# A change to a kernel

A Trainium2 kernel in raw Bass. Each change is traced through the code before it is run; then its result is given, and at the end why.

## The inputs

From the reference program:

~~~python
D_MODEL = 1024
BATCH = 1
SEQ = 2048
DEPTH = 1
DEC_BATCH = 1
DEC_SEQ = 32
PAST_LEN = 2048
CHUNK = 64
LEFT_CHUNKS = 8
BAND = (LEFT_CHUNKS + 1) * CHUNK
ATTN_WIDTH = D_MODEL // 2
N_HEADS = 8
HEAD_DIM = ATTN_WIDTH // N_HEADS
CONV_WIDTH = D_MODEL - ATTN_WIDTH
CONV_KERNEL = 31
REL_CLIP = 128
N_REL = 2 * REL_CLIP + 1
D_FF = -(-8 * D_MODEL // (3 * 256)) * 256
D_IN = 3 * ATTN_WIDTH + 2 * CONV_WIDTH
RMS_EPS = 1e-6
LN_EPS = 1e-5
NEG_INF = -1e30
kernel_name = "hymba_style_streaming_conformer_step"
_drawn_inputs = setup_inputs
def setup_inputs(seed: int = 0) -> dict:
    key = jax.random.key(seed)
    ks = jax.random.split(key, 20)
    f32 = jnp.float32
    nrm = lambda k, shape, scale: jax.random.normal(k, shape, f32) * scale
    w_past = min(LEFT_CHUNKS * CHUNK, PAST_LEN)
    return {
        "x_prompt": nrm(ks[0], (BATCH, SEQ, D_MODEL), 1.0),
        "x_sample": nrm(ks[1], (DEC_BATCH, DEC_SEQ, D_MODEL), 1.0),
        "cache_k": nrm(ks[2], (DEPTH, DEC_BATCH, w_past, N_HEADS, HEAD_DIM), 1.0),
        "cache_v": nrm(ks[3], (DEPTH, DEC_BATCH, w_past, N_HEADS, HEAD_DIM), 1.0),
        "state_conv": nrm(ks[4], (DEPTH, DEC_BATCH, CONV_KERNEL - 1, CONV_WIDTH), 1.0),
        "g_mix": 1.0 + nrm(ks[5], (DEPTH, D_MODEL), 0.02),
        "w_in": nrm(ks[6], (DEPTH, D_MODEL, D_IN), D_MODEL ** -0.5),
        "rel_table": nrm(ks[7], (DEPTH, N_HEADS, N_REL), 0.1),
        "w_dw": nrm(ks[8], (DEPTH, CONV_KERNEL, CONV_WIDTH), CONV_KERNEL ** -0.5),
        "b_dw": nrm(ks[9], (DEPTH, CONV_WIDTH), 0.02),
        "ln_g": 1.0 + nrm(ks[10], (DEPTH, CONV_WIDTH), 0.02),
        "ln_b": nrm(ks[11], (DEPTH, CONV_WIDTH), 0.02),
        "w_out": nrm(ks[12], (DEPTH, D_MODEL, D_MODEL), D_MODEL ** -0.5),
        "g_ffn": 1.0 + nrm(ks[13], (DEPTH, D_MODEL), 0.02),
        "w_gate": nrm(ks[14], (DEPTH, D_MODEL, D_FF), D_MODEL ** -0.5),
        "w_up": nrm(ks[15], (DEPTH, D_MODEL, D_FF), D_MODEL ** -0.5),
        "w_down": nrm(ks[16], (DEPTH, D_FF, D_MODEL), D_FF ** -0.5),
        "g_final": 1.0 + nrm(ks[17], (D_MODEL,), 0.02),
    }
def setup_inputs(seed=0):
    import zlib
    import numpy as np
    out = dict(_drawn_inputs(seed))
    spreads = {}
    factors = {'rel_table': 8.0,
     'b_dw': 3.404,
     'ln_g': 5.073,
     'ln_b': 6.289,
     'g_ffn': 3.922,
     'g_final': 2.865}
    for name, (base, spread) in spreads.items():
        noise = np.random.default_rng([zlib.crc32(name.encode()), seed]).standard_normal(out[name].shape)
        drawn = base * np.exp(spread * noise) if base else spread * noise
        out[name] = __import__('jax').numpy.asarray(drawn.astype(out[name].dtype))
    for name, factor in factors.items():
        out[name] = (out[name] * factor).astype(out[name].dtype)
    return out
~~~

## The kernel

This version passes the check below. Parts that the changes do not touch are left out, as marked.

~~~python
from contextlib import ExitStack
import concourse.bass as bass
from concourse import mybir
F32 = mybir.dt.float32
F32R = mybir.dt.float32r
ALU = mybir.AluOpType
ACT = mybir.ActivationFunctionType
AX_X = mybir.AxisListType.X
P = 128
D = 1024
KD = D // P
SEQ = 2048
TB = 512
NB = SEQ // TB
DEC = 32
W0 = TB + DEC
H = 8
HD = 64
AW = H * HD
FT = AW // P
CHUNK = 64
NPAIR = TB // P
BANDW = 640
FAR = 384
NEAR = BANDW - FAR
# ... lines 26 to 29 left out
F_CHUNKS = [8, 8, 6]
RMS_EPS = 1e-6
LN_EPS = 1e-5
NEG = -1e30
Q_SCALE = HD ** -0.5
U_IN, U_OUT = 20, 8
UNITS = U_IN + U_OUT + sum(2 * c + KD for c in F_CHUNKS)
C_GMIX, C_GFFN, C_GFIN = 0, 8, 16
C_BDW, C_LNG, C_LNB = 24, 28, 32
# ... lines 39 to 41 left out
C_ALL = C_PAST + FT * PAST
def unit_base(b, stage):
    u = UNITS * b
    if stage == "w_in":
        return u
    if stage == "w_out":
        return u + U_IN
    u += U_IN + U_OUT
    c = int(stage[-1])
    u += sum(2 * f + KD for f in F_CHUNKS[:c])
    return u if stage.startswith("gate_up") else u + 2 * F_CHUNKS[c]
def dve_evac_base(b, stage):
    return unit_base(b, stage) - (U_IN - 8) * (b + (stage != "w_in"))
def band_tiles(b, p):
    return [j for j in range(5) if b > 0 or p + j >= NPAIR]
def n_pairs(b):
    return NPAIR + (b == 0)
def build(nc, w_units, x_prompt, x_sample, cache_k, cache_v, consts, rel_near,
          y_prompt, y_sample, nk_prompt, nv_prompt, nc_prompt, nk_sample, nv_sample, nc_sample):
    ctx = ExitStack()
    with ctx:
        def sb(name, shape, dt=F32):
            return ctx.enter_context(nc.sbuf_tensor(name, shape, dt))
        def sem(name):
            return ctx.enter_context(nc.semaphore(name))
        x = sb("x", [P, KD, W0])
        kT = sb("kT", [P, FT, 2 * TB + DEC])
# ... lines 69 to 72 left out
        bias = sb("bias", [P, H, NEAR])
        cst = sb("cst", [P, C_ALL])
        rstd = sb("rstd", [P, W0])
        tmp = sb("tmp", [P, 2, W0])
        x_in = sb("x_in", [P, 2, D])
        ident = sb("ident", [P, P])
        ones_d = sb("ones_d", [P, P])
        ones_c = sb("ones_c", [P, P])
        mask_q = sb("mask_q", [P, P], F32R)
        mask_k = sb("mask_k", [P, CHUNK], F32R)
        tail = sb("tail", [P, FT, PAST])
        tail_s = sb("tail_s", [P, FT, PAST])
        small = sb("small", [P, 64])
        sums = sb("sums", [P, 2, 2, NPAIR + 1])
        inverse = sb("inverse", [P, NPAIR + 1])
        tick = sb("tick", [P, 2])
        at = [0]
        def reserve(name, n_bytes):
            at[0] = -(-nc.sbuf_base // 32) * 32
            sb(name, [P, n_bytes // 4 + 16])
# ... lines 93 to 103 left out
        a_hi = place("a_hi", [P, KD, W0], F32R)
        a_lo = place("a_lo", [P, KD, W0], F32R)
        pT = place("pT", [P, 2, BANDW], start=base)
        k_st1 = place("k_st1", [P, 2 * TB + DEC], F32R)
        q_hi1 = place("q_hi1", [P, 640], F32R)
        q_lo1 = place("q_lo1", [P, 640], F32R)
# ... lines 110 to 115 left out
        q_hi = place("q_hi", [P, 640], F32R)
        q_lo = place("q_lo", [P, 640], F32R)
        k_st = place("k_st", [P, 2 * TB + DEC], F32R)
        k_of, q_hi_of, q_lo_of = [k_st, k_st1], [q_hi, q_hi1], [q_lo, q_lo1]
# ... lines 120 to 128 left out
        bank = [ctx.enter_context(nc.psum_tensor(f"bank{i}", [P, 512], F32)) for i in range(8)]
        t_bank = [bank[4], bank[5]]
        far_bank, near_bank = bank[4], bank[5]
        o_bank = [bank[6], bank[7]]
        io_bank = [[bank[4], bank[5]], [bank[6], bank[7]]]
        w_landed = [sem(f"w_landed{i}") for i in range(4)]
        w_high = sem("w_high")
        w_split = sem("w_split")
        unit_done = sem("unit_done")
        dve_freed = sem("dve_freed")
        act_freed = sem("act_freed")
        st_pe, st_act, st_dve = sem("st_pe"), sem("st_act"), sem("st_dve")
        setup_pool, setup_dve = sem("setup_pool"), sem("setup_dve")
        small_in, cache_in = sem("small_in"), sem("cache_in")
        x_landed = [sem(f"x_landed{i}") for i in range(NPAIR + 1)]
        io_turned, io_act, io_dve = sem("io_turned"), sem("io_act"), sem("io_dve")
# ... lines 145 to 157 stand in the diff
        out_landed = [sem(f"out_landed{i}") for i in range(NPAIR + 1)]
        cache_out = sem("cache_out")
        cache_turned_pe, cache_turned = sem("cache_turned_pe"), sem("cache_turned")
        block = ctx.enter_context(nc.Block())
        def parts(b):
            return [(0, TB, False)] + ([(TB, W0, True)] if b == 0 else [])
# ... lines 164 to 170 left out
        def width(b):
            return W0 if b == 0 else TB
# ... lines 173 to 175 left out
        def pairs_before(b):
            return H * sum(n_pairs(i) for i in range(b))
        def far_pairs(b):
            return [p for p in range(n_pairs(b)) if p == NPAIR or band_tiles(b, p)[0] < 3]
        def fars_before(b, h, p):
            return (H * sum(len(far_pairs(i)) for i in range(b)) + h * len(far_pairs(b))
                    + sum(f < p for f in far_pairs(b)))
# ... lines 183 to 186 left out
        def squares_base(b, part):
            return 20 * b + {"conv": 0, "w_out": FT, "down": FT + KD}[part]
        def low_base(b, part):
            return 3 * KD * b + {"w_in": 0, "w_out": KD, "gate_up": 2 * KD}[part]
# ... lines 191 to 203 left out
        def pair_slot(b, h, p):
            return (h * n_pairs(b) + p) % 2
        def head_tile(i, h):
            return slice(i + h // 2, i + h // 2 + 1) if isinstance(i, int) else bass.ds(i + h // 2, 1)
# ... lines 208 to 231 left out
        def _(pool):
# ... lines 233 to 247 left out
            def split(i, js=range(4), first=False):
                for j in js:
# ... lines 250 to 253 left out
                    pool.tensor_scalar(w_hi[:, j % 2, :], w_raw[:, j, :], 1.0, 1.0,
                                       ALU.mult, ALU.mult).then_inc(w_high, 1)
                    pool.wait_ge(w_high, i * 4 + (j + 1))
                    pool.tensor_tensor(w_lo[:, j % 2, :], w_raw[:, j, :], w_hi[:, j % 2, :].bitcast(F32),
                                       ALU.subtract).then_inc(w_split, 1)
            def low_operands(b, i, h):
                r0, r1, par = HD * (h % 2), HD * (1 - h % 2), h % 2
                w, k1 = (W0, 2 * TB + DEC) if b == 0 else (TB, 2 * TB)
                hp = head_tile(i, h)
                qh = q[r0:r0 + HD, hp, 0:w].rearrange("p a n -> p (a n)")
                high = q_hi_of[par][r0:r0 + HD, 0:w].bitcast(F32)
                pool.wait_ge(qk_high, i * 2 + (H * b + h + 1))
                pool.tensor_tensor(tick[r0:r0 + 32, 1:2], tick[r0:r0 + 32, 0:1], tick[r0:r0 + 32, 0:1], ALU.add)
                for o in (0, HD):
                    pool.tensor_tensor(q_lo_of[par][o:o + HD, 0:w], qh, high, ALU.subtract)
                pool.tensor_tensor(k_of[par][r1:r1 + HD, 0:k1],
                                   kT[r0:r0 + HD, hp, 0:k1].rearrange("p a n -> p (a n)"),
                                   k_of[par][r0:r0 + HD, 0:k1].bitcast(F32), ALU.subtract).then_inc(qk_low, 1)
            QUADS, IN_QUADS = UNITS // 4, U_IN // 4
            for b in range(NB):
                if b == 0:
# ... lines 275 to 283 stand in the diff
                    low_operands(b, i, 3)
                pool.wait_ge(qk_low, H * (b + 1))
# ... lines 286 to 289 left out
        def _(pe):
            pe.wait_ge(setup_pool, 1)
            stage_no = [0]
            def enter():
                if stage_no[0]:
                    pe.wait_ge(st_act, stage_no[0])
                    pe.wait_ge(st_dve, stage_no[0])
# ... lines 297 to 307 stand in the diff
                                wh = w_hi[:, j % 2, k * P:(k + 1) * P]
                                wl = w_lo[:, j % 2, k * P:(k + 1) * P]
                                if j == 0 and c0 == 0:
                                    pe.wait_ge(ready, ready_base + k + 1)
                                pe.matmul(out, wh, hi[:, k, c0:c1], start=(k == 0), stop=False)
                                pe.matmul(out, wh, lo[:, k, c0:c1], start=False, stop=False)
# ... lines 314 to 320 stand in the diff
                    last = pe.matmul((sample if s else main)[:, 0:c1 - c0], ones[:, :], rstd[:, c0:c1],
                                     start=True, stop=True)
                return last
# ... lines 324 to 333 left out
            for b in range(NB):
# ... lines 335 to 343 left out
                for t in range(n_pairs(b)):
                    n_tok = tokens(t)
                    pe.wait_ge(x_landed[t], 16 * (b + 1) if t < NPAIR else 16)
                    for half in range(2):
# ... lines 348 to 352 left out
                                                input_tile(t)[0:n_tok, k * P:(k + 1) * P],
                                                ident[0:n_tok, 0:n_tok])
# ... lines 355 to 363 stand in the diff
                        pe.wait_ge(v_turned, FT * b + t - 1)
                    for n in range(NPAIR):
                        last = pe.transpose(t_bank[t % 2][:, n * P:(n + 1) * P], probs[:, t, n * P:(n + 1) * P],
                                            ident[:, :])
# ... lines 368 to 386 stand in the diff
                        c0 = TB
                    else:
                        c0 = p * P
                        runs = []
                        for j in band_tiles(b, p):
# ... lines 392 to 397 left out
                    for bk, o0, o1, key in runs:
# ... lines 399 to 401 left out
                        last = pe.matmul(bank[bk][:, o0:o1], q_lo_of[par][:, c0:c0 + P], kk, start=False,
                                         stop=not masked)
                        if masked:
                            last = pe.matmul(bank[bk][:, 0:CHUNK], mask_q[:, :], mask_k[:, :],
                                             start=False, stop=True)
                    last.then_inc(scores, 1)
# ... lines 408 to 414 stand in the diff
                        if tiles:
                            pe.wait_ge(copied, n + 1)
                            for j, keys in tiles:
# ... lines 418 to 426 stand in the diff
                        pe.wait_ge(far_copied, i * (2 * len(far_pairs(b))) + (fars_before(b, h, p) + 2))
                    pe.wait_ge(near_copied, pair + 2)
                    for j, keys in far + near:
                        tile = phys(b, p + j) if p < NPAIR else NPAIR + j
                        last = pe.matmul(o_bank[h % 2][:, p * HD:(p + 1) * HD],
                                         pT[0:keys, pair_slot(b, h, p), j * P:(j + 1) * P],
                                         v[0:keys, tile, bass.ds(i * P + h * HD, HD)],
                                         start=(j, keys) == (far + near)[0], stop=(j, keys) == near[-1])
                    if p == npair - 1:
                        last.then_inc(pv_done, 1)
                def step(i, h, first=False, ending=False, last=False):
                    for p in range(npair):
                        if p + 2 < npair:
                            score(i, h, p + 2)
                        elif not last:
# ... lines 442 to 452 stand in the diff
                if b in CUT:
                    enter()
                    first, n_tok, n_t = (2 * TB, DEC, 1) if b == 0 else ((b % 2) * TB, P, NPAIR)
# ... lines 456 to 478 left out
                pe.wait_ge(sq_used, 2 + squares_base(b, "w_out") + KD)
                column_sum(b, ones_d, bank[6], bank[7]).then_inc(summed, 1)
# ... lines 481 to 483 left out
                pe.wait_ge(sq_used, 2 + squares_base(b, "down") + KD)
# ... lines 485 to 489 left out
                for t in range(n_pairs(b)):
                    n_tok = tokens(t)
                    for half in range(2):
                        pe.wait_ge(x_gained, KD * b + 4 * half + 4)
# ... lines 494 to 501 left out
        def _(act):
            stage_no = [0]
# ... lines 504 to 511 stand in the diff
                    act.wait_ge(st_dve, stage_no[0])
            def leave():
                act.drain().then_inc(st_act, 1)
                stage_no[0] += 1
# ... lines 516 to 519 left out
            def input_norms(b):
                junk = tmp[:, :, :].rearrange("p a n -> p (a n)")[:, 0:D]
                done = sum(n_pairs(i) for i in range(b))
                for t in range(n_pairs(b)):
                    n = tokens(t)
                    act.wait_ge(x_landed[t], 16 * (b + 1) if t < NPAIR else 16)
                    act.activation(junk[0:n, :], input_tile(t)[0:n, :], ACT.Square,
                                   accum_out=small[0:n, 24 + t:25 + t]).then_inc(act_chain, 1)
# ... lines 528 to 530 left out
                act.activation(small[:, 24:28], small[:, 24:28], ACT.Sqrt, bias=RMS_EPS,
                               scale=1.0 / D).then_inc(col_root, 1)
            fetch(0)
            for t in range(FT):
                act.wait_ge(cache_turned_pe, t + 1)
                act.activation(kT[:, t, TB:2 * TB], t_bank[t % 2][:, :], ACT.Copy).then_inc(cache_turned, 1)
# ... lines 537 to 542 left out
            for b in range(NB):
                for t in range(n_pairs(b)):
                    n_tok = tokens(t)
                    act.wait_ge(io_turned, 2 * n_io + 1)
                    act.activation(x[:, 0:4, t * P:t * P + n_tok],
                                   io_bank[n_io % 2][0][:, :].rearrange("p (k n) -> p k n", k=4)[:, :, 0:n_tok],
                                   ACT.Copy).then_inc(io_act, 1)
                    n_io += 1
                def split_high(part):
                    for k in range(KD):
                        act.wait_ge(scaled, (2 * b + (part == "gate_up")) * KD + k + 1)
                        act.activation(a_hi[:, k, 0:width(b)], tmp[:, k % 2, 0:width(b)],
                                       ACT.Copy).then_inc(high_ready, 1)
                def root(main, sample, eps):
                    for c0, c1, s in parts(b):
                        last = act.activation(rstd[:, c0:c1], (sample if s else main)[:, 0:c1 - c0], ACT.Sqrt,
                                              bias=eps)
                    last.then_inc(root_ready, 1)
                split_high("w_in")
                u0 = unit_base(b, "w_in")
                for c in range(FT):
                    act.wait_ge(unit_done, u0 + 2 * c + 2)
                    if c >= 2:
                        act.wait_ge(dve_freed, 4 + dve_evac_base(b, "w_in") + 2 * (c - 1))
                    for c0, c1, group in halves_of(b):
# ... lines 568 to 574 stand in the diff
                            src = bank[group + t][:, off:off + c1 - c0]
                            if n == 0:
                                last = act.activation(q[:, t, c0:c1], src, ACT.Copy, scale=Q_SCALE)
# ... lines 578 to 582 left out
                        last.then_inc(act_freed, 1)
                for t in range(FT):
                    act.wait_ge(v_turned_pe, FT * b + t + 1)
                    if b == 0:
                        act.activation(v[0:DEC, 2 * NPAIR, t * P:(t + 1) * P],
                                       bank[6 + t % 2][0:DEC, 0:P], ACT.Copy)
                    c = (b % 2) * NPAIR
# ... lines 590 to 595 stand in the diff
                    act.wait_ge(centred, FT * b + k + 1)
                    act.wait_ge(sq_used, squares_base(b, "conv") + k + 1)
                    for c0, c1, s in parts(b):
                        last = act.activation(tmp[:, k % 2, c0:c1], y_part(k, c0, c1, s), ACT.Square)
# ... lines 600 to 624 stand in the diff
                    if p == NPAIR:
                        r, near1 = DEC, TB + DEC
                    else:
# ... lines 628 to 634 stand in the diff
                def copy_far(i, h, p):
                    if p in far_pairs(b):
                        act.wait_ge(far_turned, i * (2 * len(far_pairs(b))) + (fars_before(b, h, p) + 1))
# ... lines 638 to 643 stand in the diff
                        if p:
                            copy_far(i, h, p - 1)
                        elif not first:
# ... lines 647 to 654 stand in the diff
                if b in CUT:
                    enter()
                    n_tok, n_t = (DEC, 1) if b == 0 else (P, NPAIR)
                    nk, nv, ncv = (nk_sample, nv_sample, nc_sample) if b == 0 else (nk_prompt, nv_prompt, nc_prompt)
                    r0 = TB - DEC if b == 0 else 0
                    for t in range(n_t):
                        act.wait_ge(cache_turned_pe, cached + 1)
                        dst = rows[0:n_tok, t // 2, (t % 2) * AW:(t % 2 + 1) * AW]
                        act.activation(dst, t_bank[0][0:n_tok, :], ACT.Copy).then_inc(cache_turned, 1)
                        cached += 1
                        act.wait_ge(cache_turned, cached)
                        act.dma_start(nk[r0 + t * P:r0 + t * P + n_tok, :], dst).then_inc(cache_out, 16)
                    act.wait_ge(cache_turned_pe, cached + 1)
                    act.activation(rstd[0:PAST, 0:AW], t_bank[1][0:PAST, :], ACT.Copy).then_inc(cache_turned, 1)
                    cached += 1
                    act.wait_ge(cache_turned, cached)
                    act.dma_start(ncv, rstd[0:PAST, 0:AW]).then_inc(cache_out, 16)
                    if b == 0:
                        act.dma_start(nv[r0:r0 + DEC, :], v[0:DEC, 2 * NPAIR, :]).then_inc(cache_out, 16)
# ... lines 674 to 706 left out
                for c, nf in enumerate(F_CHUNKS):
                    u0 = unit_base(b, f"gate_up{c}")
# ... lines 709 to 733 left out
                for t in range(n_pairs(b)):
# ... lines 735 to 739 left out
                    act.activation(rows[0:n_tok, t % NPAIR, 0:512], io_bank[n_io % 2][0][0:n_tok, :], ACT.Copy,
                                   scale=small[0:n_tok, 32 + 2 * t:33 + 2 * t]).then_inc(io_act, 1)
# ... lines 742 to 749 left out
        def _(dve):
            stage_no = [0]
            made = [0]
            def link(ins, at=None, lag=0):
                ins.then_inc(chain, 1)
                made[0] += 1
                dve.wait_ge(chain, made[0] - lag if at is None else at + (made[0] - lag))
            def enter():
                if stage_no[0]:
                    dve.wait_ge(st_pe, stage_no[0])
                    dve.wait_ge(st_act, stage_no[0])
            def leave():
                dve.drain().then_inc(st_dve, 1)
                stage_no[0] += 1
# ... lines 764 to 769 stand in the diff
            dve.memset(small[:, 57:58], 0.0).then_inc(prod_low, 2)
            leave()
# ... lines 772 to 785 left out
            for b in range(NB):
# ... lines 787 to 829 left out
                def gate(c):
# ... lines 831 to 836 left out
                    last.then_inc(dve_freed, 2)
                def first_tap(c):
                    dve.tensor_scalar(y[:, c, 0:YWb], u[:, c, 0:YWb],
                                      cst[:, C_WDW + c * TAPS:C_WDW + c * TAPS + 1],
                                      cst[:, C_BDW + c:C_BDW + c + 1], ALU.mult, ALU.add).then_inc(chain, 1)
                    made[0] += 1
                def taps(c0, turn0, turn1):
                    n0 = made[0]
                    with dve.Fori(turn0, turn1) as i:
                        for s in range(6):
                            for c in range(2):
                                dve.wait_ge(chain, i * 12 + (n0 - 12 * turn0 + s * 2 + c - 1))
                                dve.scalar_tensor_tensor(
                                    out=y[:, c0 + c, 0:YWb], in0=u[:, c0 + c, bass.ds(i * 6 + (s + 1), YWb)],
                                    scalar=cst[:, bass.ds(i * 6 + (C_WDW + (c0 + c) * TAPS + s + 1), 1)],
                                    in1=y[:, c0 + c, 0:YWb], op0=ALU.mult, op1=ALU.add).then_inc(chain, 1)
                    made[0] += 12 * (turn1 - turn0)
                gate(0)
                gate(1)
# ... lines 856 to 863 stand in the diff
                dve.tensor_copy(tail[:, :, :], u[:, :, TB:TB + PAST])
                if b == 0:
# ... lines 866 to 870 left out
                def y_part(k, c0, c1, s):
                    return y[:, k, TB + PAST:TB + PAST + DEC] if s else y[:, k, c0:c1]
                for k in range(1, FT):
                    for c0, c1, s in parts(b):
                        last = dve.tensor_tensor(rstd[:, c0:c1], y_part(0, c0, c1, s) if k == 1 else rstd[:, c0:c1],
                                                 y_part(k, c0, c1, s), ALU.add)
                    if k < FT - 1:
# ... lines 878 to 883 stand in the diff
                        last = dve.tensor_tensor(yp, yp, bank[1 if s else 0][:, 0:c1 - c0], ALU.subtract)
                    last.then_inc(centred, 1)
                link(dve.memset(rstd[:, 0:w], 0.0))
                def add_square(n, slot, part, at=0):
                    n1 = squares_base(b, part) + n
                    dve.wait_ge(sq_ready, at + (n1 + 1))
                    dve.wait_ge(sq_used, at + (n1 + 2))
# ... lines 891 to 911 stand in the diff
                    dve.wait_ge(scores, i * (2 * npair) + (pairs_before(b) + h * npair + p + 1))
                    s, m = 2 * pair_slot(b, h, p), 8 * pair_slot(b, h, p)
                    if p == NPAIR:
                        r, far0, near0, near1 = DEC, 0, 0, P + DEC
# ... lines 916 to 934 stand in the diff
                    for j0, j1, keys in ([(3, 4, P), (4, 5, DEC)] if p == NPAIR else
                                         [(tile_parts(b, p)[1][0][0], 5, P)]):
                        last = dve.tensor_copy(pT[0:keys, slot, j0 * P:j1 * P],
                                               near_bank[0:keys, (j0 - 3) * P:(j1 - 3) * P])
                    last.then_inc(near_copied, 1)
                def take_output(i, h):
                    head, par = i * 2 + (H * b + h), h % 2
# ... lines 942 to 946 left out
                    dve.tensor_tensor(inverse[:, 0:NPAIR], sums[:, par, 0, 0:NPAIR], sums[:, par, 1, 0:NPAIR],
                                      ALU.add).then_inc(totals, 1)
                    dve.wait_ge(totals, i * 4 + (2 * (H * b + h) + 1))
                    if b == 0:
                        dve.reciprocal(inverse[0:DEC, NPAIR:], inverse[0:DEC, NPAIR:])
                    dve.reciprocal(inverse[:, 0:NPAIR], inverse[:, 0:NPAIR]).then_inc(totals, 1)
                    dve.wait_ge(totals, i * 4 + (2 * (H * b + h) + 2))
# ... lines 954 to 958 left out
                def step(i, h, first=False, ending=False, last=False):
                    made[0] = n0 + h * per_head
                    for p in range(npair):
# ... lines 962 to 964 left out
                        elif not first:
                            copy_near(i, h - 1, npair - 2 + p)
# ... lines 967 to 972 stand in the diff
                take_output(H // 2 - 2, 3)
                made[0] = n0 + H * per_head
                leave()
                if b in CUT:
                    enter()
# ... lines 978 to 983 left out
                def add_residual(stage, part=None):
                    u0 = unit_base(b, stage)
                    if part:
                        link(dve.memset(rstd[:, 0:w], 0.0))
                    with dve.Fori(0, 2) as i:
                        for j in range(4):
                            dve.wait_ge(unit_done, i * 4 + (u0 + j + 1))
# ... lines 991 to 993 left out
                            last.then_inc(dve_freed, 1)
# ... lines 995 to 1000 left out
                for c, nf in enumerate(F_CHUNKS):
                    u0 = unit_base(b, f"gate_up{c}")
                    with dve.Fori(0, nf // 2) as i:
                        for j in range(2):
                            dve.wait_ge(gate_ready, i * 2 + (gate_base(b, c) + j + 1))
                            dve.wait_ge(unit_done, i * 4 + (u0 + 2 * j + 2))
# ... lines 1007 to 1009 left out
                            last.then_inc(dve_freed, 2)
                            dve.wait_ge(prod_high, i * 2 + (prod_base(b, c) + j + 1))
                            f = bass.ds(i * 2 + j, 1)
                            dve.tensor_tensor(act_lo[:, f, 0:w].rearrange("p a n -> p (a n)"), tmp[:, j, 0:w],
                                              act_hi[:, f, 0:w].rearrange("p a n -> p (a n)").bitcast(F32),
                                              ALU.subtract).then_inc(prod_low, 1)
# ... lines 1016 to 1019 left out
                dve.reciprocal(small[:, 32:40], small[:, 32:40]).then_inc(out_rstd, 1)
# ... lines 1021 to 1023 left out
                for t in range(n_pairs(b)):
                    n_tok = tokens(t)
                    if t == NPAIR:
                        dve.wait_ge(out_landed[0], 16 * (b + 1))
                    dve.wait_ge(io_turned, 2 * n_io + 2)
                    dve.tensor_scalar(rows[0:n_tok, t % NPAIR, 512:D], io_bank[n_io % 2][1][0:n_tok, :],
# ... lines 1030 to 1036 stand in the diff
    from concourse.bass_utils import run_bass_kernel_spmd
    nc = bacc.Bacc("TRN2", target_bir_lowering=False, num_devices=1)
    a = {k: np.asarray(v_) for k, v_ in inputs.items()}
    def unit(w, n, k0=0, kt=KD):
        t = w[k0 * P:(k0 + kt) * P, n * P:(n + 1) * P].reshape(kt, P, P).transpose(1, 0, 2).reshape(P, kt * P)
# ... lines 1042 to 1044 left out
    w_in, w_out, w_g, w_u, w_d = (a[n][0] for n in ("w_in", "w_out", "w_gate", "w_up", "w_down"))
# ... lines 1046 to 1086 left out
~~~

## The check

Each version is built for the chip and then run in the instruction-level simulator with its race detector on. The run must end, and the outputs must be finite and agree with the reference within bounds. A version can fail by a data race, a semaphore race, a deadlock, NaN or inf, wrong values, a read of memory that it has not written, or a refusal by the build. The simulator fills memory that was never written with NaN and refuses most reads of bytes that still belong to an earlier tile. The race detector takes semaphore waits and drains, with what follows from them, as order. Queue order serves between TensorE's matmuls and transposes, except in the row-tile case below; on another engine it does not order a compute instruction's write after an earlier compute instruction's read, whatever the distance. It also counts as data races, when nothing orders them, two engines on one PSUM bank and 32-partition quadrant, reads included; two matmuls from different row tiles of one tiling mode into one bank and quadrant; and two Pool instructions in which different Q7 cores both read or both write the same 16 partitions, the cores being counted from each operand's start partition. A wait on an engine's compute instruction covers its earlier compute instructions. Most reads of SBUF or PSUM bytes last written under another tensor's name are refused, padding included.

## Change 1, to the kernel above

~~~diff
--- before.py
+++ after.py
@@ -145,13 +145,15 @@
         col_root, diag_ready, rstd_spread = sem("col_root"), sem("diag_ready"), sem("rstd_spread")
         sq_ready, sq_used, summed, root_ready = sem("sq_ready"), sem("sq_used"), sem("summed"), sem("root_ready")
         scaled, high_ready, a_low = sem("scaled"), sem("high_ready"), sem("a_low")
-        y_sum, mean_ready, centred, y_scaled = sem("y_sum"), sem("mean_ready"), sem("centred"), sem("y_scaled")
+        y_sum, mean_ready, centred = sem("y_sum"), sem("mean_ready"), sem("centred")
+        conv_rstd, y_scaled = sem("conv_rstd"), sem("y_scaled")
         gate_ready, prod_high, prod_low = sem("gate_ready"), sem("prod_high"), sem("prod_low")
         v_turned_pe, v_turned = sem("v_turned_pe"), sem("v_turned")
         x_gained, out_summed, out_root, out_rstd = sem("x_gained"), sem("out_summed"), sem("out_root"), sem("out_rstd")
         chain, act_chain, pool_chain = sem("chain"), sem("act_chain"), sem("pool_chain")
         qk_high, qk_low = sem("qk_high"), sem("qk_low")
-        scores, shift_ready, exp_done = sem("scores"), sem("shift_ready"), sem("exp_done")
+        scores, shift_ready = sem("scores"), sem("shift_ready")
+        far_exp, exp_done = sem("far_exp"), sem("exp_done")
         far_turned, near_turned = sem("far_turned"), sem("near_turned")
         far_copied, near_copied = sem("far_copied"), sem("near_copied")
         pv_done, totals, o_done, o_turned = sem("pv_done"), sem("totals"), sem("o_done"), sem("o_turned")
@@ -275,9 +277,11 @@
                     split(0, first=True)
                 with pool.Fori(QUADS * b + (b == 0), QUADS * b + IN_QUADS) as i:
                     split(i)
+                pool.wait_ge(w_split, UNITS * b + U_IN)
+                low_operands(b, 0, 0)
+                pool.wait_ge(qk_low, H * b + 1)
                 split(QUADS * b + IN_QUADS, js=(0, 1))
                 pool.wait_ge(w_split, UNITS * b + U_IN + 2)
-                low_operands(b, 0, 0)
                 low_operands(b, 0, 1)
                 with pool.Fori(0, H // 2 - 1) as i:
                     low_operands(b, i, 2)
@@ -297,11 +301,13 @@
             def leave():
                 pe.drain().then_inc(st_pe, 1)
                 stage_no[0] += 1
-            def linear(b, stage, u0, quads, hi, lo, kt, freed, freed_base, ready, ready_base):
+            def linear(b, u0, quads, hi, lo, kt, freed, freed_base, ready, ready_base, gates=None):
                 with pe.Fori(0, quads) as i:
                     for j in range(4):
                         pe.wait_ge(w_split, i * 4 + (u0 + j + 1))
                         pe.wait_ge(freed, i * 4 + (freed_base + j + 1))
+                        if gates is not None and j % 2 == 0:
+                            pe.wait_ge(dve_freed, gates + j + 2)
                         for c0, c1, group in halves_of(b):
                             out = bank[group + j][:, 0:c1 - c0]
                             for k in range(kt):
@@ -314,7 +320,7 @@
                                 last = pe.matmul(out, wl, hi[:, k, c0:c1], start=False, stop=(k == kt - 1))
                         last.then_inc(unit_done, 1)
             def project(b, stage, hi, lo, kt, quads, ready, ready_base):
-                linear(b, stage, unit_base(b, stage), quads, hi, lo, kt, dve_freed, dve_evac_base(b, stage),
+                linear(b, unit_base(b, stage), quads, hi, lo, kt, dve_freed, dve_evac_base(b, stage),
                        ready, ready_base)
             def column_sum(b, ones, main, sample):
                 for c0, c1, s in parts(b):
@@ -355,9 +361,8 @@
                         last.then_inc(io_turned, 1)
                     n_io += 1
                 project(b, "w_in", a_hi, a_lo, KD, 2, a_low, low_base(b, "w_in"))
-                pe.wait_ge(dve_freed, 4 + dve_evac_base(b, "w_in") + 8)
-                linear(b, "w_in", unit_base(b, "w_in") + 8, 3, a_hi, a_lo, KD, act_freed, 12 * b,
-                       a_low, low_base(b, "w_in"))
+                linear(b, unit_base(b, "w_in") + 8, 3, a_hi, a_lo, KD, act_freed, 12 * b,
+                       a_low, low_base(b, "w_in"), gates=4 + dve_evac_base(b, "w_in") + 4)
                 pe.wait_ge(act_freed, 4 + 12 * (b + 1))
                 for t in range(FT):
                     if t >= 2:
@@ -368,19 +373,16 @@
                     if b == 0:
                         last = pe.transpose(bank[6 + t % 2][0:DEC, 0:P], probs[:, t, TB:W0], ident[:, :])
                     last.then_inc(v_turned_pe, 1)
-                pe.wait_ge(y_sum, b + 1)
-                column_sum(b, ones_c, bank[0], bank[1]).then_inc(mean_ready, 1)
-                pe.wait_ge(sq_used, 2 + squares_base(b, "conv") + FT)
-                column_sum(b, ones_c, bank[2], bank[3]).then_inc(summed, 1)
-                leave()
-                enter()
                 npair = n_pairs(b)
                 def score(i, h, p):
                     pair = i * (2 * npair) + (pairs_before(b) + h * npair + p)
                     par = h % 2
                     if p == 0:
                         pe.wait_ge(qk_low, i * 2 + (H * b + h + 1))
-                    pe.wait_ge(exp_done, pair + 1)
+                    pe.wait_ge(shift_ready, pair + 1)
+                    h2, p2 = (h, p - 2) if p >= 2 else (h - 1, p - 2 + npair)
+                    if p2 in far_pairs(b) and (p >= 2 or h or not isinstance(i, int)):
+                        pe.wait_ge(far_exp, i * (2 * len(far_pairs(b))) + (fars_before(b, h2, p2) + 1))
                     s = 2 * pair_slot(b, h, p)
                     if p == NPAIR:
                         runs = [(s, 0, FAR, TB), (s + 1, 0, P + DEC, TB + FAR)]
@@ -408,7 +410,7 @@
                 def turn(i, h, p):
                     pair = i * (2 * npair) + (pairs_before(b) + h * npair + p)
                     far = i * (2 * len(far_pairs(b))) + fars_before(b, h, p)
-                    pe.wait_ge(exp_done, pair + 3)
+                    pe.wait_ge(exp_done, pair + 1)
                     for tiles, tb, copied, n, turned in ((tile_parts(b, p)[0], far_bank, far_copied, far, far_turned),
                                                          (tile_parts(b, p)[1], near_bank, near_copied, pair,
                                                           near_turned)):
@@ -418,9 +420,11 @@
                                 last = pe.transpose(tb[0:keys, (j % 3) * P:(j % 3 + 1) * P],
                                                     probs[:, p, j * P:j * P + keys], ident[:, :])
                             last.then_inc(turned, 1)
-                def weigh(i, h, p):
+                def weigh(i, h, p, first=False):
                     pair = i * (2 * npair) + (pairs_before(b) + h * npair + p)
                     far, near = tile_parts(b, p)
+                    if p == 0 and first:
+                        pe.wait_ge(root_ready, 2 * b + 1)
                     if p == 0:
                         pe.wait_ge(o_done, i * 2 + (H * b + h + 1))
                     if far:
@@ -442,11 +446,16 @@
                             score(i, h + 1, p + 2 - npair)
                         turn(i, h, p)
                         if p:
-                            weigh(i, h, p - 1)
+                            weigh(i, h, p - 1, first)
                         elif not first:
                             weigh(i, h - 1, npair - 1)
+                pe.wait_ge(v_turned, FT * (b + 1))
+                pe.wait_ge(y_sum, b + 1)
+                column_sum(b, ones_c, o_bank[0], o_bank[1]).then_inc(mean_ready, 1)
                 score(0, 0, 0)
                 score(0, 0, 1)
+                pe.wait_ge(sq_used, 2 + squares_base(b, "conv") + FT)
+                column_sum(b, ones_c, o_bank[0], o_bank[1]).then_inc(summed, 1)
                 attend(pe, step)
                 weigh(H // 2 - 2, 3, npair - 1)
                 leave()
@@ -504,8 +513,7 @@
             act.wait_ge(small_in, 32)
             act.wait_ge(setup_pool, 1)
             act.activation(small[:, 63:64], cst[:, 0:1], ACT.Copy).then_inc(act_freed, 4)
-            act.activation(small[:, 62:63], cst[:, 0:1], ACT.Copy).then_inc(exp_done, 2)
-            act.activation(small[:, 61:62], cst[:, 0:1], ACT.Copy).then_inc(far_copied, 1)
+            act.activation(small[:, 62:63], cst[:, 0:1], ACT.Copy).then_inc(far_copied, 1)
             def enter():
                 if stage_no[0]:
                     act.wait_ge(st_pe, stage_no[0])
@@ -568,7 +576,18 @@
                         last = act.activation(tmp[:, c % 2, c0:c1],
                                               bank[group + (2 * c + 1) % 4][:, 0:c1 - c0], ACT.Sigmoid)
                     last.then_inc(gate_ready, 1)
+                def qk_operands(i, h):
+                    r0, par, hp = HD * (h % 2), h % 2, head_tile(i, h)
+                    qh = q[r0:r0 + HD, hp, 0:width(b)].rearrange("p a n -> p (a n)")
+                    for o in (0, HD):
+                        act.activation(q_hi_of[par][o:o + HD, 0:width(b)], qh, ACT.Copy)
+                    act.activation(k_of[par][r0:r0 + HD, 0:k1], kT[r0:r0 + HD, hp, 0:k1].rearrange("p a n -> p (a n)"),
+                                   ACT.Copy).then_inc(qk_high, 1)
+                k1 = 2 * TB + DEC if b == 0 else 2 * TB
                 for n in range(3):
+                    if n == 2:
+                        act.wait_ge(act_freed, 4 + 12 * b + 8)
+                        qk_operands(0, 0)
                     for t in range(FT):
                         act.wait_ge(unit_done, u0 + 8 + 4 * n + t + 1)
                         for c0, c1, group, off, s in pieces_of(b):
@@ -590,6 +609,7 @@
                     act.activation(v[:, c:c + NPAIR, t * P:(t + 1) * P],
                                    t_bank[t % 2][:, :].rearrange("p (k n) -> p k n", k=4),
                                    ACT.Copy).then_inc(v_turned, 1)
+                qk_operands(0, 1)
                 def y_part(k, c0, c1, s):
                     return y[:, k, TB + PAST:TB + PAST + DEC] if s else y[:, k, c0:c1]
                 for k in range(FT):
@@ -600,25 +620,9 @@
                     last.then_inc(sq_ready, 1)
                 act.wait_ge(summed, 2 * b + 1)
                 root(bank[2], bank[3], LN_EPS)
-                for k in range(FT):
-                    act.wait_ge(y_scaled, FT * b + k + 1)
-                    for c0, c1, s in parts(b):
-                        yp = y_part(k, c0, c1, s)
-                        act.activation(yp, yp, ACT.Silu, bias=cst[:, C_LNB + k:C_LNB + k + 1],
-                                       scale=cst[:, C_LNG + k:C_LNG + k + 1])
-                leave()
-                enter()
                 npair = n_pairs(b)
-                k1 = 2 * TB + DEC if b == 0 else 2 * TB
-                def qk_operands(i, h):
-                    r0, par, hp = HD * (h % 2), h % 2, head_tile(i, h)
-                    qh = q[r0:r0 + HD, hp, 0:width(b)].rearrange("p a n -> p (a n)")
-                    for o in (0, HD):
-                        act.activation(q_hi_of[par][o:o + HD, 0:width(b)], qh, ACT.Copy)
-                    act.activation(k_of[par][r0:r0 + HD, 0:k1], kT[r0:r0 + HD, hp, 0:k1].rearrange("p a n -> p (a n)"),
-                                   ACT.Copy).then_inc(qk_high, 1)
                 def exponentials(i, h, p):
-                    act.wait_ge(shift_ready, i * (2 * npair) + (pairs_before(b) + h * npair + p + 1))
+                    act.wait_ge(shift_ready, i * (2 * npair) + (pairs_before(b) + h * npair + p + 3))
                     slot, par = pair_slot(b, h, p), h % 2
                     s, m = 2 * slot, 8 * slot
                     r, far0, near0, near1 = P, 0, 0, BANDW
@@ -628,7 +632,8 @@
                         far0, near0 = band_tiles(b, p)[0] * P, max(band_tiles(b, p)[0] - 3, 0) * P
                     if p in far_pairs(b):
                         act.activation(probs[0:r, p, far0:FAR], bank[s][0:r, far0:FAR], ACT.Exp,
-                                       bias=small[0:r, m + 2:m + 3], accum_out=sums[0:r, par, 0, p:p + 1])
+                                       bias=small[0:r, m + 2:m + 3],
+                                       accum_out=sums[0:r, par, 0, p:p + 1]).then_inc(far_exp, 1)
                     near = probs[0:r, p, FAR + near0:near1]
                     act.activation(near, near, ACT.Exp, bias=small[0:r, m + 3:m + 4],
                                    accum_out=sums[0:r, par, 1, p:p + 1]).then_inc(exp_done, 1)
@@ -638,6 +643,13 @@
                         c0 = tile_parts(b, p)[0][0][0] * P
                         act.activation(pT[:, pair_slot(b, h, p), c0:FAR], far_bank[:, c0:FAR],
                                        ACT.Copy).then_inc(far_copied, 1)
+                def normed_swish():
+                    for k in range(FT):
+                        act.wait_ge(y_scaled, FT * b + k + 1)
+                        for c0, c1, s in parts(b):
+                            yp = y_part(k, c0, c1, s)
+                            act.activation(yp, yp, ACT.Silu, bias=cst[:, C_LNB + k:C_LNB + k + 1],
+                                           scale=cst[:, C_LNG + k:C_LNG + k + 1])
                 def step(i, h, first=False, ending=False, last=False):
                     for p in range(npair):
                         exponentials(i, h, p)
@@ -647,8 +659,8 @@
                             copy_far(i, h - 1, npair - 1)
                     if not ending:
                         qk_operands(i, h + 2)
-                qk_operands(0, 0)
-                qk_operands(0, 1)
+                    if first:
+                        normed_swish()
                 attend(act, step)
                 copy_far(H // 2 - 2, 3, npair - 1)
                 leave()
@@ -764,6 +776,7 @@
             dve.memset(sums[:, :, :, :], 0.0)
             dve.memset(tail[:, :, :], 0.0).then_inc(dve_freed, 4)
             dve.memset(small[:, 60:61], 0.0).then_inc(near_copied, 1)
+            dve.memset(small[:, 61:62], 0.0).then_inc(shift_ready, 2)
             dve.memset(small[:, 59:60], 0.0).then_inc(o_done, 2)
             dve.wait_ge(small_in, 32)
             dve.memset(small[:, 58:59], 0.0).then_inc(sq_used, 2)
@@ -856,8 +869,9 @@
                 dve.wait_ge(dve_freed, 4 + dve_evac_base(b, "w_in") + 4)
                 first_tap(0)
                 first_tap(1)
-                taps(0, 0, 3)
+                taps(0, 0, 2)
                 gate(2)
+                taps(0, 2, 3)
                 gate(3)
                 taps(0, 3, 5)
                 dve.wait_ge(dve_freed, 4 + dve_evac_base(b, "w_in") + 8)
@@ -878,6 +892,9 @@
                         link(last)
                 last.then_inc(y_sum, 1)
                 dve.wait_ge(mean_ready, b + 1)
+                if b == 0:
+                    for t in (q_hi, q_lo, q_hi1, q_lo1):
+                        dve.memset(t[:, W0:640].bitcast(F32), 0.0)
                 for k in range(FT):
                     for c0, c1, s in parts(b):
                         yp = y_part(k, c0, c1, s)
@@ -891,21 +908,8 @@
                     dve.tensor_tensor(rstd[:, 0:w], rstd[:, 0:w], tmp[:, slot, 0:w], ALU.add).then_inc(sq_used, 1)
                 for k in range(FT):
                     add_square(k, k % 2, "conv")
-                dve.wait_ge(root_ready, 2 * b + 1)
-                link(dve.reciprocal(rstd[:, 0:w], rstd[:, 0:w]))
-                for k in range(FT):
-                    for c0, c1, s in parts(b):
-                        yp = y_part(k, c0, c1, s)
-                        last = dve.tensor_tensor(yp, yp, rstd[:, c0:c1], ALU.mult)
-                    last.then_inc(y_scaled, 1)
-                leave()
-                enter()
                 npair = n_pairs(b)
                 per_head = shift_links(b)
-                if b == 0:
-                    for t in (q_hi, q_lo, q_hi1, q_lo1):
-                        last = dve.memset(t[:, W0:640].bitcast(F32), 0.0)
-                    link(last)
                 n0 = made[0]
                 def shifts(i, h, p):
                     here = i * (2 * per_head)
@@ -916,19 +920,19 @@
                     else:
                         r, far0, near0, near1 = P, band_tiles(b, p)[0] * P, max(band_tiles(b, p)[0] - 3, 0) * P, NEAR
                     out = probs[0:r, p, FAR + near0:FAR + near1]
-                    far_max, top = small[0:r, m:m + 1], small[0:r, m + 1:m + 2]
+                    far_max, near_max = small[0:r, m:m + 1], small[0:r, m + 1:m + 2]
+                    near_shift, far_shift = small[0:r, m + 3:m + 4], small[0:r, m + 2:m + 3]
                     farb = cst[0:r, bass.ds(i * 2 + (C_FARB + h), 1)]
                     hb = bias[0:r, bass.ds(i * 2 + h, 1), near0:near1].rearrange("p a n -> p (a n)")
                     if p in far_pairs(b):
                         link(dve.tensor_tensor(out, bank[s + 1][0:r, near0:near1], hb, ALU.add), here, 1)
-                        link(dve.reduce_max(far_max, bank[s][0:r, far0:FAR], AX_X), here, 1)
-                        link(dve.reduce_max(top, out, AX_X), here)
-                        link(dve.tensor_scalar(top, far_max, farb, top, ALU.add, ALU.max), here)
-                        dve.tensor_scalar(small[0:r, m + 2:m + 3], top, -1.0, farb, ALU.mult, ALU.add)
+                        link(dve.tensor_reduce(far_max, bank[s][0:r, far0:FAR], AX_X, ALU.max, negate=True), here, 1)
+                        link(dve.tensor_reduce(near_max, out, AX_X, ALU.max, negate=True), here)
+                        link(dve.tensor_scalar(near_shift, far_max, farb, near_max, ALU.subtract, ALU.min), here)
+                        dve.tensor_scalar(far_shift, near_shift, farb, None, ALU.add).then_inc(shift_ready, 1)
                     else:
                         link(dve.tensor_tensor(out, bank[s + 1][0:r, near0:near1], hb, ALU.add), here)
-                        link(dve.reduce_max(top, out, AX_X), here)
-                    dve.tensor_scalar(small[0:r, m + 3:m + 4], top, -1.0, None, ALU.mult).then_inc(shift_ready, 1)
+                        dve.tensor_reduce(near_shift, out, AX_X, ALU.max, negate=True).then_inc(shift_ready, 1)
                 def copy_near(i, h, p):
                     dve.wait_ge(near_turned, i * (2 * npair) + (pairs_before(b) + h * npair + p + 1))
                     slot = pair_slot(b, h, p)
@@ -967,6 +971,17 @@
                         if p == 3 and not first:
                             take_output(i, h - 1)
                     assert made[0] == n0 + (h + 1) * per_head
+                    if first:
+                        normalize_conv()
+                def normalize_conv():
+                    dve.wait_ge(root_ready, 2 * b + 1)
+                    dve.reciprocal(rstd[:, 0:w], rstd[:, 0:w]).then_inc(conv_rstd, 1)
+                    dve.wait_ge(conv_rstd, b + 1)
+                    for k in range(FT):
+                        for c0, c1, s in parts(b):
+                            yp = y_part(k, c0, c1, s)
+                            last = dve.tensor_tensor(yp, yp, rstd[:, c0:c1], ALU.mult)
+                        last.then_inc(y_scaled, 1)
                 attend(dve, step)
                 for p in (npair - 2, npair - 1):
                     copy_near(H // 2 - 2, 3, p)
@@ -1030,7 +1045,7 @@
                                       small[0:n_tok, 32 + 2 * t:33 + 2 * t], None, ALU.mult).then_inc(io_dve, 1)
                     n_io += 1
 def shift_links(b):
-    return sum(4 if p == NPAIR or band_tiles(b, p)[0] < 3 else 2 for p in range(n_pairs(b)))
+    return sum(4 if p == NPAIR or band_tiles(b, p)[0] < 3 else 1 for p in range(n_pairs(b)))
 def kernel(**inputs):
     import numpy as np
     import concourse.bacc as bacc
~~~

### Trace

1. Hunks in order.
- Semaphores `conv_rstd` and `far_exp` are new.
- Pool: `low_operands(b, 0, 0)` moves ahead of the two w_out splits.
- `linear` loses `stage` and gains `gates`, a wait on `dve_freed` for even j.
- `project` follows the new signature; w_in's second part uses the gates.
- PE: both conv `column_sum` calls and the `leave()`/`enter()` pair go; `score` waits on `shift_ready` and `far_exp`.
- `turn` waits for `exp_done` pair + 1.
- `weigh` gains `first` and a wait on `root_ready`.
- PE: the column sums return, both into `o_bank[0]`, `o_bank[1]`, around two `score` calls.
- ACT: the initial credit of `exp_done` goes; small column 62 now credits `far_copied`.
- ACT: `qk_operands` moves up, called for head 0 before n == 2 and for head 1 after the v copies.
- ACT: the Silu block and stage boundary go; `exponentials` waits with + 3; `far_exp` is incremented; `normed_swish` runs at the end of the first step.
- DVE: credit of 2 on `shift_ready`; taps split around `gate(2)`; q padding memsets move before centring; normalisation moves into the first step; shifts are negated reductions; `shift_links` counts 1 for a pair with no far part.

2. The credits. Initially `shift_ready` is 2. `score` of pair n waits for n + 1, so n − 1 real shifts: pair n − 2 has been shifted. Pairs 0 and 1 need 1 and 2, both met. `exponentials` of pair n waits n + 3, which is n + 1 real shifts: its own is included. `turn` waits `exp_done` ≥ pair + 1, consistent with the removed credit of 2. `far_copied` keeps its credit of 1. These counts close.

3. The link counts. A far pair makes four links: the addition, two reductions and one `tensor_scalar`; a near pair makes one. `shift_links` returns 4 and 1. Signs: `far_max` holds −max(far), so `near_shift` = min(−far − farb, −near) = −top, and `far_shift` = −top + farb. That equals the old arithmetic. The final `far_shift` follows the fourth link, which waits with lag 0, so its read of `near_shift` is ordered.

4. The taps. `taps(0, 0, 2)` adds 24 to `made`; `taps(0, 2, 3)` then has n0 already raised, and its first wait is i·12 + n0 − 24 − 1 with i = 2, which is n0 − 1, the previous write of that channel. The body of `gate` is partly left out, but its printed end increments `dve_freed` only. This closes.

5. The gates. The passing code waited for `4 + dve_evac_base + 8` before all of units 8 to 19. The new form waits base + 4 + 4 + j + 2 at j = 0 and 2: base + 4 + 6 and base + 4 + 8. DVE frees by 2 per gate, so j = 0 and 1 need three gates, j = 2 and 3 need four. Banks j = 0 and 1 were last read by the third gate's unit pair 4, 5. This closes.

6. The moved column sums. PE now executes, for b = 0:
`column_sum(b, ones_c, o_bank[0], o_bank[1]).then_inc(mean_ready, 1)`
`score(0, 0, 0)`
`score(0, 0, 1)`
`column_sum(b, ones_c, o_bank[0], o_bank[1]).then_inc(summed, 1)`.
With `o_bank = [bank[6], bank[7]]`, the mean goes to bank 6 for the prompt columns and bank 7 for the sample. Who reads it? DVE, after `dve.wait_ge(mean_ready, b + 1)`, runs `last = dve.tensor_tensor(yp, yp, bank[1 if s else 0][:, 0:c1 - c0], ALU.subtract)`. That line lies outside every changed line and still names banks 0 and 1. The mean is therefore never read; DVE subtracts whatever banks 0 and 1 hold.

7. What do banks 0 and 1 hold then? `score(0, 0, 0)` has `pair_slot` 0, so s = 0. For b = 0 its printed closing matmuls write `bank[bk]`, with the runs on banks s and s + 1 as the printed p == NPAIR case and DVE's own reads `bank[s]`, `bank[s + 1]` show. For b = 0, `far_pairs` contains p only if `band_tiles(0, p)[0] < 3`; p = 0 gives [4], so it is a near pair and uses at least bank 1. For p = 1 the tiles are [3, 4], again near, using bank 3.

8. Is that write ordered against DVE's read? Waits of `score(0, 0, 0)`: `qk_low` ≥ 1 and `shift_ready` ≥ 1 (already 2). The `far_exp` wait needs `p >= 2 or h or not isinstance(i, int)`; p = 0, h = 0 and i is the int 0, so it is skipped. `qk_low` 1 comes from Pool after `qk_high` 1, which ACT raises before n == 2 of the w_in copies, long before centring. None of these depends on `centred`. PE raised `mean_ready` just before, which frees DVE, and then writes bank 1 while DVE's sample part (s true, b = 0) reads bank 1 on all quadrants. Nothing orders them. The removed `leave()`/`enter()` pair had separated the two. The Trainium skill's PSUM page treats a TensorE write and a VectorE read of one bank and quadrant at once as a collision, whatever the columns. This is a data race, and it is present on every schedule as far as the recorded order goes.

9. The second sum. It too lands in banks 6 and 7, yet ACT keeps `root(bank[2], bank[3], LN_EPS)` after `summed`. For b = 0 bank 3 holds scores of `score(0, 0, 1)`, and DVE's `shifts(0, 0, 1)` reads `bank[s + 1]`, bank 3, after `scores` alone. ACT's sample root and DVE's addition are two engines on bank 3, unordered: another bank conflict. A Sqrt over scores, which may be negative, would also be wrong, but later.

10. Also, the second column sum overwrites banks 6 and 7 after `sq_used`, which follows the centring; since nobody reads bank 6 or 7 for the mean, no fault arises there.

11. The reuse of `small`. Pair n's DVE write of column m + 3 reuses pair n − 2's column, read by ACT's near exponential. `score` of n now waits on shifts and the far exponential, no longer on `exp_done`, and `turn(n − 2)` comes after `score(n)` on PE. Whether DVE is held by another wait depends on lines 962 to 964, left out. This stays open and is not needed.

12. The padding memsets of `q_hi` and others at W0:640 are read only by p = NPAIR scores, which wait on later DVE shifts; DVE queue coverage by a wait on a later instruction closes that. The aliasing of `q_hi` and `k_st` with earlier tensors is in left-out lines.

13. Ranking. First met is the centring: DVE reads banks 0 and 1 while PE's first scores write there, certain on every schedule. The bank 3 conflict, the wrong root and wrong values come after it. The forecast is a data race.

Verdict before the run: it fails with a data race (chance of passing: 3 in 100).

### Result

The version failed with a data race.

~~~text
PsumBankConflict: PSUM bank conflict (core 0): DVE READ(bank1) and the earlier PE WRITE(bank1) both use PSUM bank 1, partitions 0-31, and nothing orders them: the earlier instruction is PE instruction #1045 and engine DVE is only synchronized with PE instructions through #1043.
Prior Instruction I-1603 :  PE Matmult out=[dt.float32@bank1_set+128:[[512, 128], [1, 128]]] in=[dt.float32r@k_st_60_set:[[1056, 128], [1, 128]], dt.float32r@q_lo_59_set:[[640, 128], [1, 128]]] start_tensor_calc=False stop_tensor_calc=True tile_size=(128, 128) tile_position=(0, 0)  update:S[scores]++1
Current Instruction I-13735 : DVE TensorTensor out=[dt.float32@y_65_set+542:[[2296, 128], [1, 32]]] in=[dt.float32@y_65_set+542:[[2296, 128], [1, 32]], dt.float32@bank1_set:[[512, 128], [1, 32]]] op=AluOpType.subtract  update:S[centred]++1
~~~

## Trying a fix

Steps 6 and 8 found it: DVE's `centred` subtraction, synchronized through PE #1043, reads bank1 beside score matmul #1045. Only `o_bank` holds the sums, so both readers must name it, step 9's root included. Step 11's near shift also gets an `exp_done` wait.

~~~diff
--- before.py
+++ after.py
@@ -620,5 +620,5 @@
                     last.then_inc(sq_ready, 1)
                 act.wait_ge(summed, 2 * b + 1)
-                root(bank[2], bank[3], LN_EPS)
+                root(o_bank[0], o_bank[1], LN_EPS)
                 npair = n_pairs(b)
                 def exponentials(i, h, p):
@@ -899,5 +899,5 @@
                     for c0, c1, s in parts(b):
                         yp = y_part(k, c0, c1, s)
-                        last = dve.tensor_tensor(yp, yp, bank[1 if s else 0][:, 0:c1 - c0], ALU.subtract)
+                        last = dve.tensor_tensor(yp, yp, o_bank[1 if s else 0][:, 0:c1 - c0], ALU.subtract)
                     last.then_inc(centred, 1)
                 link(dve.memset(rstd[:, 0:w], 0.0))
@@ -915,4 +915,6 @@
                     here = i * (2 * per_head)
                     dve.wait_ge(scores, i * (2 * npair) + (pairs_before(b) + h * npair + p + 1))
+                    if b or h or p > 1 or not isinstance(i, int):
+                        dve.wait_ge(exp_done, i * (2 * npair) + (pairs_before(b) + h * npair + p - 1))
                     s, m = 2 * pair_slot(b, h, p), 8 * pair_slot(b, h, p)
                     if p == NPAIR:
~~~

The second sum waits on `sq_used`, after centring, and the first `weigh` waits on `root_ready`, so banks 6 and 7 pass in turn. The new wait counts exponentials through pair n - 2, which need only earlier shifts, so it should close the bias-column race without a deadlock. Main risk: the early operands or the late normalisation overlap something placed in left-out lines. A pass is more likely than not. Chance of passing: 76 in 100.

The patched version passed the check.

The run confirms the patched version as a whole; it was not run on a chip. The two `o_bank` readers cure the bank fault. The `exp_done` wait rests on left-out lines and was not tested alone, so its need is not proven. The words "which need only earlier shifts" were too narrow: in ACT's queue those exponentials also stand behind `copy_far` of earlier pairs, which waits on `far_turned`. Unless the left-out lines already order the two, the new wait also holds DVE's addition and maxima for pair n behind the near exponential of pair n − 2. It could stand just before the write of `near_shift` instead.

## Why change 1 failed

The deciding rule is that TensorE and VectorE may not use one PSUM bank and 32-partition quadrant without order. It stands in the check and on the Trainium skill's PSUM page. Before the change, `leave()`/`enter()` kept the scores out of the centring.

That page says the hardware does not arbitrate, so a chip is at risk of a collision, and it would subtract the wrong mean in any case.

The trace in hindsight. Steps 6 to 8 decided it, with the right cause and the right pair of instructions.

False is step 13's "DVE reads banks 0 and 1 while PE's first scores write there". For b = 0, pairs 0 and 1 are near only, so by step 7's own count the scores lie in banks 1 and 3. Of the banks that the centring reads, only bank 1 is shared.

Step 9's second fault, the root over banks 2 and 3, was not run alone; the patched version reads `o_bank` there. Steps 7 and 8 leaned on left-out lines for the runs; the message confirms bank 1.

Step 11's doubt rests on left-out lines 962 to 964. The patched version adds a wait for it, and its pass does not show whether the wait was needed. The aliasing in step 12 raised no fault in the patched version's run.

To carry over. When a change moves a matmul result to other PSUM banks or drops a stage boundary, find every reader of the banks concerned, including unchanged lines, and check which later matmuls may now write those banks unordered.
